# A change to a kernel

A Trainium2 kernel in raw Bass. Each change is traced through the code before it is run; then its result is given, and at the end why.

## The inputs

From the reference program:

~~~python
D_MODEL = 1024
BATCH = 1
SEQ = 256
DEPTH = 2
ATTN_HEAD_DIM = 64
ATTN_HEADS = D_MODEL // (2 * ATTN_HEAD_DIM)
ATTN_WIDTH = ATTN_HEADS * 2 * ATTN_HEAD_DIM
Q_BLOCK = 128
NUM_BUCKETS = 32
MAX_EXACT = NUM_BUCKETS // 2
MAX_DISTANCE = 128
SSD_D_INNER = 2 * D_MODEL
SSD_HEAD_DIM = 64
SSD_HEADS = SSD_D_INNER // SSD_HEAD_DIM
SSD_GROUPS = 4
SSD_D_STATE = 128
SSD_CONV = 4
SSD_CHUNK = 128
SSD_CONV_DIM = SSD_D_INNER + 2 * SSD_GROUPS * SSD_D_STATE
SSD_IN_DIM = 2 * SSD_D_INNER + 2 * SSD_GROUPS * SSD_D_STATE + SSD_HEADS
FFN_DIM = D_MODEL * 7 // 2
N_EXPERTS = 8
TOP_K = 2
NORM_EPS = 1e-6
kernel_name = "hybrid_diffattn_ssd_moe"
_drawn_inputs = setup_inputs
def setup_inputs(seed: int = 0) -> dict:
    key = jax.random.key(seed)
    ks = iter(jax.random.split(key, 40))
    n_even = (DEPTH + 1) // 2
    n_odd = DEPTH // 2
    def nrm(shape, scale):
        return jax.random.normal(next(ks), shape, jnp.float32) * scale
    def gain(shape):
        return 1.0 + nrm(shape, 0.02)
    dt0 = jnp.exp(jax.random.uniform(next(ks), (n_odd, SSD_HEADS), jnp.float32)
                  * (math.log(0.1) - math.log(0.001)) + math.log(0.001))
    dt_bias = dt0 + jnp.log(-jnp.expm1(-dt0))
    a_log = jnp.log(jax.random.uniform(next(ks), (n_odd, SSD_HEADS), jnp.float32, minval=1.0, maxval=16.0))
    return {
        "x": nrm((BATCH, SEQ, D_MODEL), 1.0),
        "rel_bias": nrm((NUM_BUCKETS, ATTN_HEADS), 0.5),
        "norm_mix": gain((DEPTH, D_MODEL)),
        "norm_ffn": gain((DEPTH, D_MODEL)),
        "attn_w_in": nrm((n_even, D_MODEL, 3 * ATTN_WIDTH), D_MODEL ** -0.5),
        "attn_q_gain": gain((n_even, ATTN_HEAD_DIM)),
        "attn_k_gain": gain((n_even, ATTN_HEAD_DIM)),
        "attn_lambda": nrm((n_even, 4, ATTN_HEAD_DIM), 0.1),
        "attn_subln": gain((n_even, 2 * ATTN_HEAD_DIM)),
        "attn_w_out": nrm((n_even, ATTN_WIDTH, D_MODEL), ATTN_WIDTH ** -0.5),
        "ffn_w_gate": nrm((n_even, D_MODEL, FFN_DIM), D_MODEL ** -0.5),
        "ffn_w_up": nrm((n_even, D_MODEL, FFN_DIM), D_MODEL ** -0.5),
        "ffn_w_down": nrm((n_even, FFN_DIM, D_MODEL), FFN_DIM ** -0.5),
        "ssd_w_in": nrm((n_odd, D_MODEL, SSD_IN_DIM), D_MODEL ** -0.5),
        "ssd_conv_w": nrm((n_odd, SSD_CONV, SSD_CONV_DIM), SSD_CONV ** -0.5),
        "ssd_conv_b": nrm((n_odd, SSD_CONV_DIM), 0.02),
        "ssd_dt_bias": dt_bias,
        "ssd_a_log": a_log,
        "ssd_d": gain((n_odd, SSD_HEADS)),
        "ssd_norm": gain((n_odd, SSD_D_INNER)),
        "ssd_w_out": nrm((n_odd, SSD_D_INNER, D_MODEL), SSD_D_INNER ** -0.5),
        "moe_router": nrm((n_odd, D_MODEL, N_EXPERTS), D_MODEL ** -0.5),
        "moe_w_gate": nrm((n_odd, N_EXPERTS, D_MODEL, FFN_DIM), D_MODEL ** -0.5),
        "moe_w_up": nrm((n_odd, N_EXPERTS, D_MODEL, FFN_DIM), D_MODEL ** -0.5),
        "moe_w_down": nrm((n_odd, N_EXPERTS, FFN_DIM, D_MODEL), FFN_DIM ** -0.5),
    }
def setup_inputs(seed=0):
    import zlib
    import numpy as np
    out = dict(_drawn_inputs(seed))
    spreads = {}
    factors = {}
    for name, (base, spread) in spreads.items():
        noise = np.random.default_rng([zlib.crc32(name.encode()), seed]).standard_normal(out[name].shape)
        drawn = base * np.exp(spread * noise) if base else spread * noise
        out[name] = __import__('jax').numpy.asarray(drawn.astype(out[name].dtype))
    for name, factor in factors.items():
        out[name] = (out[name] * factor).astype(out[name].dtype)
    return out
~~~

## The kernel

This version passes the check below. Parts that the changes do not touch are left out, as marked.

~~~python
import math
from contextlib import ExitStack
import numpy as np
import concourse.bass as bass
from concourse import mybir
F32 = mybir.dt.float32
F32R = mybir.dt.float32r
I32 = mybir.dt.int32
ALU = mybir.AluOpType
ACT = mybir.ActivationFunctionType
AX_X = mybir.AxisListType.X
P = 128
D = 1024
KD = D // P
T = 256
TT = T // P
HEADS = 8
HD = 64
# ... lines 19 to 21 left out
GROUPS = 4
# ... lines 23 to 46 left out
NORM_MIX, NORM_FFN, CONV_B, SSD_NORM, SUBLN, Q_GAIN, K_GAIN = 0, 16, 32, 56, 72, 73, 74
# ... lines 48 to 91 left out
class Banks:
# ... lines 93 to 95 left out
        self.at = {}
    def plan(self, name, bank, tile=None):
        self.at[name] = (bank, self.count[bank], self.fulls[bank], tile)
        self.count[bank] += 1
        self.fulls[bank] += tile is None
    def claim(self, pe, name):
        b, k = self.at[name][:2]
        if k:
            pe.wait_ge(self.free[b], k)
    def finish(self, ins, name):
        assert self.at[name][3] is None
        ins.then_inc(self.full[self.at[name][0]], 1)
# ... lines 108 to 113 left out
    def release(self, ins, name):
        ins.then_inc(self.free[self.at[name][0]], 1)
    def released(self, eng, name):
        b, k = self.at[name][:2]
        eng.wait_ge(self.free[b], k + 1)
# ... lines 119 to 144 left out
    tiles += [("ssd_b", 0), ("ssd_c", 0)] + [("ssd_x", t) for t in range(4)] + [("ssd_z", t) for t in range(4)]
    tiles += [("ssd_out", t) for t in range(4)]
# ... lines 147 to 150 left out
        tiles += [("gate", c), ("up", c)]
        if c:
            tiles.append(("down", c - 1))
    tiles.append(("down", NC_F - 1))
    return tiles
def hybrid_trunk(nc, x, rel_bias, norm_mix, norm_ffn, attn_w_in, attn_q_gain, attn_k_gain, attn_lambda,
# ... lines 157 to 166 left out
    with ExitStack() as ctx:
# ... lines 168 to 173 left out
        colB = sb("colB", [P, 80])
# ... lines 175 to 194 left out
        mem = sb("mem", [P, SLOT_AT + RING * SLOT])
        xT = mem[:, 0:HEAD].rearrange("p (k t) -> p k t", k=KD)
        sqT = mem[:, 4 * HEAD:5 * HEAD].rearrange("p (k t) -> p k t", k=KD)
        def slot_mem(s):
            return mem[:, SLOT_AT + s * SLOT:SLOT_AT + (s + 1) * SLOT]
        DENSE_SLOT = [4, 5, 6]
        EXPERT_SLOT = [3, 0, 1, 2, 4, 5, 6]
        def carve(spec, region, at, end):
            got = []
            for shape in spec:
                n = int(np.prod(shape))
                v = region[:, at:at + n]
                if len(shape) > 1:
                    names = " ".join("abc"[:len(shape)])
                    v = v.rearrange(f"p ({names}) -> p {names}", **{"abc"[i]: s for i, s in enumerate(shape)})
# ... lines 210 to 214 left out
        qT, kT, V, oT, bias, A, L, lam_in, st, sqb, rq = carve(
            [(HEADS, T), (HEADS, T), (TT, D), (HEADS, T), (HEADS, T), (2, 384), (2, 2 * 384), (4 * HD,), (2, 16),
             (2, 512), (2, 512)], *LAYER)
        hid, sg = carve([(2, 4 * T), (4, 512)], *LAYER)
        hid = hid.rearrange("p b (f t) -> p b f t", f=4)
        (xsT, BT, CT, xd, xw, Bn, cbm, stS, dec, eC, cvb, wdt, dtv, dta, da, acs, w0, alog, rg) = carve(
# ... lines 221 to 227 stand in the diff
        onehot, ubias = tables[0:BUCKETS + 1, 0:NDIST], tables[0:HEADS, 384:384 + NDIST]
        scratch = nc.dram_tensor("bias_by_distance", (HEADS, 512), F32).ap()
# ... lines 230 to 254 left out
        def C(name, n=P):
            a, b = CONSTS[name]
            return cst[0:n, a:b]
        bank = [ctx.enter_context(nc.psum_tensor(f"bank{b}", [P, 512], F32)) for b in range(8)]
# ... lines 259 to 262 left out
        def dense_tile_end(eng, tile):
            eng.wait_ge(w_used, 4 * DENSE[tile] + 4)
# ... lines 265 to 270 stand in the diff
        B.plan("rowsB", 4), B.plan("rowsA", 5), B.plan("dcol", 6), B.plan("ubias", 7)
        B.plan(("ms", 0), 6)
        for at in range(28):
            if at == BIAS_AT:
                for i in range(4):
                    B.plan(("bias", i), 4 + i % 2)
            if at in QK_MEAN_AT:
                for hf in range(2):
                    B.plan(("qk_ms", 2 * QK_MEAN_AT[at] + hf), QK_MEAN_BANK[QK_MEAN_AT[at]] + hf)
            if at in SCORES_AT:
                for m in range(2):
                    B.plan(("s", SCORES_AT[at], m), 4 + m)
# ... lines 283 to 288 left out
            if at % 4 == 0 and at < 24:
                t = at // 4
                for hf in range(2):
                    if t < 4:
                        B.plan(("qk", 2 * t + hf), 2 * (t % 2) + hf, ("attn_k" if t % 2 else "attn_q", t // 2))
                    else:
                        B.plan(("v", 2 * t - 8 + hf), 2 * (t % 2) + hf, ("attn_v", t - 4))
        for b in range(4):
            B.plan(("attn_acc", b), b, ("attn_out", 1) if b == 3 else None)
        B.plan(("ms", 1), 0)
        for c in range(NC_F):
            for hf in range(2):
                B.plan(("g", c, hf), 4 + hf, ("ffn_gate", c)), B.plan(("u", c, hf), 6 + hf, ("ffn_up", c))
# ... lines 302 to 318 stand in the diff
            B.plan(("ssd_acc", b), b, ("ssd_out", 3) if b == 3 else None)
        XNAT_BANK = {0: 5, 2: 6, 1: 7, 3: 0}
        B.plan("logits", 4)
        for i, b in XNAT_BANK.items():
            B.plan(("xnat", i), b)
        B.plan("rank", 2), B.plan("list0", 7)
        dense_uses = list(B.count)
        J = Banks(full, free, None)
        for c in range(NC_F):
            J.plan(("g", c), c % 2), J.plan(("hidT", c), 6)
        J.plan(("gather", 0), 1), J.plan(("gather", 1), 3)
        J.plan("list", 7)
# ... lines 331 to 368 left out
        taps_done = sem("taps_done")
# ... lines 370 to 381 left out
        xw_ready, arg1_ready, dec_ready, m_ready, ce_ready = (sem(n) for n in (
            "xw_ready", "arg1_ready", "dec_ready", "m_ready", "ce_ready"))
        cbm_ready = sem("cbm_ready")
        z_silu, gated, y_sq, y_rstd, y_ready = (sem(n) for n in ("z_silu", "gated", "y_sq", "y_rstd", "y_ready"))
# ... lines 386 to 425 left out
        def _(sp):
# ... lines 427 to 443 left out
            sp.dma_start(lam_in, attn_lambda.rearrange("o a d -> o (a d)").broadcast_to([P, 4 * HD])).then_inc(in_lam, 16)
# ... lines 445 to 451 left out
            def job_tiles(e, job, first):
                for m, (kind, c) in enumerate(ET):
# ... lines 454 to 458 left out
                    elif slot < 3:
                        sp.wait_ge(y_ready, GROUPS)
# ... lines 461 to 473 left out
        def _(pool):
# ... lines 475 to 490 left out
            nc.gpsimd.tensor_tensor(router[:, :, :], router[:, :, :],
                                    colB[:, NORM_FFN + KD:NORM_FFN + 2 * KD].unsqueeze(2).broadcast_to([P, KD, E]),
# ... lines 493 to 499 left out
            def scale_z(g):
                for hf in range(2):
                    B.released(pool, ("z", g, hf))
                    z_ = zr[:, 4 * g + 2 * hf:4 * g + 2 * hf + 2, :]
                    nc.gpsimd.tensor_tensor(z_, z_, rstd[:, 0:T].unsqueeze(1).broadcast_to([P, 2, T]),
# ... lines 505 to 510 stand in the diff
                nc.gpsimd.tensor_tensor(xw[:, g % 2, :].rearrange("p (h d) -> p h d", d=HD),
# ... lines 512 to 525 stand in the diff
            pool.dma_start(out[0].rearrange("(a p) n -> p a n", p=P), xnat[:, :, :]).then_inc(summed, 16)
            pool.wait_ge(token_rate, 1)
# ... lines 528 to 530 left out
            pool.wait_ge(w_used, WQ + 4 * EXPERT["gate", 2])
# ... lines 532 to 569 left out
        def _(pe):
            def mm(o, lhsT, rhs, start, stop, shared=False):
                return nc.tensor.matmul(o, lhsT, rhs, start=start, stop=stop, skip_group_check=shared)
# ... lines 573 to 603 left out
            def keep_busy(b, products, width=512, moving=cst):
                for _ in range(products):
                    mm(bank[b][:, 0:width], C("ident"), moving[:, 0:width], True, True)
            def project(tile, banks, q, fresh=None):
                if fresh and q == 0:
                    keep_busy(banks[0], 2)
                if fresh == 0 and q == 0:
                    keep_busy(banks[0], 3, 512, xin[:, 0, :])
                if fresh is not None:
                    pe.wait_ge(h_lo, 4 * fresh + q + 1)
                for j in range(2):
                    w = parts(tile, q, j)
                    k = 2 * q + j
                    for m in range(4):
                        last = three(bank[banks[m // 2]][:, (m % 2) * T:(m % 2 + 1) * T],
# ... lines 619 to 625 stand in the diff
                    act, n = row_input(tile)
                    if tile == ("ffn_down", NC_F - 1):
                        B.claim(pe, ("conv", 0))
# ... lines 629 to 634 stand in the diff
                            pe.wait_ge(o_lo, 2 * tile[1] + q // 2 + 1)
                    w = parts(tile, q, 0)
                    for m in range(KD):
                        b = m // 2
                        if first and q == 0 and m % 2 == 0:
                            B.claim(pe, (acc, b))
                        last = three(bank[b][:, (m % 2) * T:(m % 2 + 1) * T], [p[:, m * P:(m + 1) * P] for p in w],
                                     [act[:, part, q, :] for part in range(2)],
                                     first and q == 0 and m % 2 == 0, last_tile and q == 3 and m % 2 == 1)
                        if last_tile and q == 3 and m in (1, 3, 5):
                            B.finish(last, (acc, b))
                    last.then_inc(w_used, 1)
# ... lines 647 to 739 left out
            def step_products():
# ... lines 741 to 744 left out
                for tt in range(TT):
                    for k in range(KD):
                        last = mm(bank[1][:, tt * P:(tt + 1) * P], xT[:, k, tt * P:(tt + 1) * P],
                                  wdt[:, k, :].unsqueeze(1).broadcast_to([P, P // SH, SH]), k == 0, k == KD - 1)
                B.finish(last, "dt")
            def decay_products():
                B.claim(pe, "acs")
                pe.wait_ge(da_ready, 1)
                for c in range(TT):
                    mm(bank[2][:, c * SH:(c + 1) * SH], C("upto"), da[:, c, :], True, True)
                B.finish(mm(bank[2][:, 64:64 + SH], C("ones"), da[:, 0, :], True, True), "acs")
            def group_inputs(g):
                pe.wait_ge(conv_out, 4 + 2 * g + 2)
# ... lines 758 to 775 stand in the diff
                for q in range(4):
                    if t == 1 and q == 1:
                        mean_of_sum(2)
                    if t == 1 and q == 2:
                        step_products()
# ... lines 781 to 794 stand in the diff
                    for c in range(TT):
                        B.claim(pe, ("ab", g, half, c))
                        for q in range(4):
                            h = g * HPG + 4 * half + q
                            last = mm(bank[4 + 2 * half + c][:, q * P:(q + 1) * P],
# ... lines 800 to 812 stand in the diff
                        o = bank[1 + half][HD * (q % 2):HD * (q % 2 + 1), (q // 2) * T:(q // 2 + 1) * T]
                        ch = (4 * half + q) * HD
                        mm(o[:, 0:P], xd[:, g % 2, ch:ch + HD], dec[:, 2 * half, q * P:(q + 1) * P], True, True)
                        mm(o[:, P:T], xd[:, g % 2, 512 + ch:512 + ch + HD], dec[:, 2 * half + 1, q * P:(q + 1) * P],
# ... lines 817 to 832 stand in the diff
                B.released(pe, ("ssd_acc", b))
                for k in (2 * b, 2 * b + 1):
                    for tt in range(TT):
                        last = mm(bank[4][:, tt * P:(tt + 1) * P], xT[:, k, tt * P:(tt + 1) * P],
                                  router[:, k, :].unsqueeze(1).broadcast_to([P, P // E, E]),
                                  k == 0 and tt == 0, k == KD - 1 and tt == TT - 1, True)
            B.finish(last, "logits")
            for i in XNAT_BANK:
                B.claim(pe, ("xnat", i))
                for k in range(4):
                    last = nc.tensor.transpose(bank[XNAT_BANK[i]][:, k * P:(k + 1) * P],
                                               xT[:, 4 * (i % 2) + k, (i // 2) * P:(i // 2 + 1) * P], C("ident"))
                B.finish(last, ("xnat", i))
# ... lines 846 to 955 left out
        def _(act):
# ... lines 957 to 961 left out
            def logs_and_exps():
                nc.scalar.preload_act_table_set("natural_log_exp_and_others")
# ... lines 964 to 1055 left out
            def silu_gate(c):
                for hf in range(2):
                    B.released(act, ("g", c, hf))
                    fn(sg[:, 2 * (c % 2) + hf, :], sg[:, 2 * (c % 2) + hf, :], ACT.Silu).then_inc(gate_silu_done, 1)
# ... lines 1060 to 1065 left out
            def conv_first_tap(t, halves):
                for i in halves:
# ... lines 1068 to 1070 left out
                    for j in range(2):
                        blk = conv_block(i) + j
# ... lines 1073 to 1075 left out
            def conv_silu(k):
                act.wait_ge(taps_done, k + 1)
                dest = BT if k < 2 else CT if k < 4 else xsT
                at = 2 * k - (0 if k < 2 else 4 if k < 4 else 8)
                fn(dest[:, at:at + 2, :], cvb[:, k % 2, :], ACT.Silu).then_inc(conv_out, 1)
            def ssd_decays():
# ... lines 1082 to 1085 left out
                fn(dta[:, :, :], dta[:, :, :], ACT.Ln, bias=C("one")).then_inc(sp_ln, 1)
            def core(g):
                B.ready(act, ("state", g))
                if g >= 2:
                    B.ready(act, ("y", g - 2, 1))
                B.release(nc.scalar.copy(stS[:, g % 2, :], bank[1][:, :]), ("state", g))
                for half in range(2):
                    for c in range(TT):
                        if c == 0:
                            B.released(act, ("ab", g, half, 0))
                        else:
                            act.wait_ge(arg1_ready, 2 * g + half + 1)
                        fn(dec[:, 2 * half + c, :], dec[:, 2 * half + c, :], ACT.Exp).then_inc(dec_ready, 1)
                    B.ready(act, ("ab", g, half, 1))
                    if g:
                        B.ready(act, ("y", g - 1, half))
                    B.release(fn(eC[:, half, :], bank[4 + 2 * half + 1][:, :], ACT.Exp), ("ab", g, half, 1))
# ... lines 1103 to 1107 left out
            def gate_silu(groups):
                for g in groups:
                    act.wait_ge(z_scaled, 2 * g + 2)
                    fn(zr[:, 4 * g:4 * g + 4, :], zr[:, 4 * g:4 * g + 4, :], ACT.Silu).then_inc(z_silu, 1)
            def gated_squares(groups):
                for g in groups:
                    act.wait_ge(gated, g + 1)
                    fn(zr[:, 4 * g:4 * g + 4, :], xsT[:, 4 * g:4 * g + 4, :], ACT.Square).then_inc(y_sq, 1)
            def y_rms(g):
                B.ready(act, ("y_ms", g))
                if g >= 2:
                    act.wait_ge(y_ready, g - 1)
                B.release(fn(rg[:, g % 2, :], bank[4 + g][:, 0:T], ACT.Ln, bias=C("eps")), ("y_ms", g))
                B.released(act, ("y_ms", g))
# ... lines 1122 to 1127 stand in the diff
            def constant_columns():
                for name, dest, src in (("rowsB", colB[:, 16:ROWS_B], bank[4][:, 16:ROWS_B]),
# ... lines 1130 to 1133 left out
                    B.release(nc.scalar.copy(dest, src), name)
            B.ready(act, "mix")
            B.release(nc.scalar.copy(colB[:, 0:16], bank[2][:, 0:16]), "mix")
            B.released(act, "mix")
# ... lines 1138 to 1141 left out
            for n, (kind, t) in enumerate(DT):
# ... lines 1143 to 1159 left out
                if before == ("ssd_c", 0):
                    act.wait_ge(w0_arg, 1)
                    fn(w0, w0, ACT.Exp).then_inc(w0_ready, 1)
                    conv_silu(0)
# ... lines 1164 to 1183 stand in the diff
                    squares(0)
                if before == ("attn_out", 1):
                    raw_hi(1, 2)
                    raw_hi(1, 3)
                    squares(1)
                if before == ("ffn_down", NC_F - 1):
# ... lines 1190 to 1197 stand in the diff
                if (kind, t) == ("ffn_up", 0):
                    logs_and_exps()
                    token_rms(1, T + TT)
                    silu_gate(0)
                if (kind, t) == ("ssd_c", 0):
                    logs_and_exps()
# ... lines 1204 to 1210 left out
                    fn(small[:, 22:24], small[:, 20:22], ACT.Exp).then_inc(lam_exp, 1)
                if (kind, t) == ("ffn_down", NC_F - 2):
# ... lines 1213 to 1227 stand in the diff
                    B.release(nc.scalar.copy(xnat[:, i // 2, (i % 2) * 512:(i % 2 + 1) * 512], bank[b][:, :]), ("xnat", i))
                for tt in range(TT):
                    B.released(act, ("xnat", 2 * tt))
                    B.released(act, ("xnat", 2 * tt + 1))
# ... lines 1232 to 1234 left out
                chain.link(fn(squared, squared, ACT.Ln, bias=C("eps"), scale=1.0 / D))
# ... lines 1236 to 1281 left out
                        tile_finished(act, ("gate", c), job)
# ... lines 1283 to 1286 left out
                    if tile == ("gate", 0):
# ... lines 1288 to 1304 left out
        def _(dve):
            chain = Chain(dve, dve_step)
            link = chain.link
            V_ = nc.vector
            tt_, ts_, stt = V_.tensor_tensor, V_.tensor_scalar, V_.scalar_tensor_tensor
# ... lines 1310 to 1312 left out
            def bias_and_skip_tables():
                dve.wait_ge(in_const, 16)
                dve.wait_ge(in_misc, 16 * N_MISC)
                V_.memset(relb[BUCKETS:BUCKETS + 1, :], MASKED).then_inc(relb_set, 1)
                ts_(small[0:SH, 0:16], C("pair_of", SH), small[0:SH, 16:17], None, ALU.mult).then_inc(relb_set, 1)
# ... lines 1318 to 1326 left out
            def per_token(out, src):
                return tt_(out, src, rstd[:, 0:T].unsqueeze(1).broadcast_to([P, 2, T]), ALU.mult)
            def two(v):
                return v.rearrange("p (a t) -> p a t", a=2)
# ... lines 1331 to 1392 left out
            def attention(at):
# ... lines 1394 to 1427 left out
                if at in O_SCALE_AT:
# ... lines 1429 to 1436 left out
                    V_.tensor_copy(small[:, 31:32], small[:, 24:25]).then_inc(o_ready, 1)
# ... lines 1438 to 1467 left out
            def decays():
# ... lines 1469 to 1471 left out
                stt(out=da[:, :, :], in0=dtv[:, :, :], scalar=-1.0,
                    in1=alog[:, 0, :].unsqueeze(1).broadcast_to([P, TT, SH]), op0=ALU.mult,
                    op1=ALU.mult).then_inc(da_ready, 1)
            def decay_sums():
                B.ready(dve, "acs")
                link(V_.tensor_copy(acs[:, :, :], bank[2][:, 0:TT * SH].rearrange("p (c h) -> p c h", c=TT)))
                link(tt_(w0, bank[2][:, 64:64 + SH], acs[:, 0, :], ALU.subtract))
                B.release(V_.tensor_copy(small[:, 30:31], small[:, 24:25]), "acs")
                V_.tensor_copy(small[:, 31:32], small[:, 24:25]).then_inc(w0_arg, 1)
            def conv_scale(i):
                dve.wait_ge(rstd_ready, 3)
# ... lines 1483 to 1489 stand in the diff
                    sh = 3 - tap
                    for j in range(2):
                        blk = conv_block(i) + j
                        o = cvb[:, i % 2, j * T + sh:(j + 1) * T]
                        last = stt(out=o, in0=xr[:, i % 2, j * T:(j + 1) * T - sh],
                                   scalar=colA[:, 24 * tap + blk:24 * tap + blk + 1], in1=o, op0=ALU.mult, op1=ALU.add)
                    if tap < 2:
                        link(last)
                last.then_inc(taps_done, 1)
            def core_inputs(g):
                for c in range(TT):
                    B.ready(dve, ("xn", g, c))
# ... lines 1502 to 1508 stand in the diff
                        B.ready(dve, ("cb", g))
# ... lines 1510 to 1521 stand in the diff
                        if g and c == 0:
                            B.ready(dve, ("y", g - 1, half))
                        for q in range(4):
                            h = g * HPG + 4 * half + q
                            last = ts_(dec[:, 2 * half + c, q * P:(q + 1) * P],
                                       bank[4 + 2 * half + c][:, q * P:(q + 1) * P], acs[:, c, h:h + 1], 0.0,
                                       ALU.subtract, ALU.min)
                        if c == 0:
                            B.release(last, ("ab", g, half, 0))
                        else:
                            last.then_inc(arg1_ready, 1)
                dve.wait_ge(cbm_ready, g + 1)
                for half in range(2):
                    for c in range(TT):
                        dve.wait_ge(dec_ready, 4 * g + 2 * half + c + 1)
                        o = dec[:, 2 * half + c, :].rearrange("p (h l) -> p h l", l=P)
                        tt_(o, o, cbm[:, g % 2, c * P:(c + 1) * P].unsqueeze(1).broadcast_to([P, 4, P]),
                            ALU.mult).then_inc(m_ready, 1)
            def skip(g):
                for half in range(2):
                    B.ready(dve, ("y", g, half))
                    for j in range(2):
                        blk = 4 * g + 2 * half + j
                        last = stt(out=xsT[:, blk, :], in0=xsT[:, blk, :], scalar=dcol[:, blk:blk + 1],
                                   in1=bank[1 + half][:, j * T:(j + 1) * T], op0=ALU.mult, op1=ALU.add)
                    B.release(last, ("y", g, half))
            def gate(groups):
                for g in groups:
                    dve.wait_ge(z_silu, g + 1)
                    for half in range(2):
# ... lines 1552 to 1568 stand in the diff
            split(0, 0)
            raw_lo(0, 1)
            split(0, 1)
            for n, (kind, t) in enumerate(DT):
# ... lines 1573 to 1581 left out
                if before in (("attn_out", 1), ("ffn_down", NC_F - 1)):
                    acc = "attn_acc" if before[0] == "attn_out" else "ffn_acc"
                    for b in range(3):
                        residual(acc, b)
                    raw_lo(DENSE_NORM[before], 0)
                    residual(acc, 3)
# ... lines 1588 to 1591 left out
                    hidden(before[1])
                if before == ("ffn_gate", 1):
# ... lines 1594 to 1614 stand in the diff
                split(n, 3)
                if n == 0:
                    raw_lo(0, 3)
# ... lines 1618 to 1626 stand in the diff
                    gate_scale(0)
                if before == ("ffn_up", 0):
                    hidden(0)
                if (kind, t) == ("ssd_c", 0):
                    conv_scale(0)
                    conv_scale(1)
                    conv_taps(0)
# ... lines 1634 to 1641 left out
                if (kind, t) == ("ffn_down", NC_F - 2):
                    hidden_lo(NC_F - 1)
# ... lines 1644 to 1657 stand in the diff
                hi, lo = (wsplit[:, EXPERT_BUFFER[q], part, :].rearrange("p (k n) -> p k n", n=w.shape[2])
                          for part in range(2))
                tt_(lo, quarter(w, q), hi.bitcast(F32), ALU.subtract).then_inc(w_lo, 1)
            first_lo(0)
            for b in range(4):
                residual("ssd_acc", b)
# ... lines 1664 to 1667 left out
            B.release(V_.tensor_copy(lg_, bank[4][:, 0:TT * P].rearrange("p (t e) -> p t e", e=P)[:, :, 0:E]), "logits")
            B.released(dve, "logits")
# ... lines 1670 to 1700 left out
            def pass_places():
# ... lines 1702 to 1704 left out
                V_.tensor_copy(flag[:, 1:2], flag[:, 0:1]).then_inc(flag_ready, 1)
# ... lines 1706 to 1723 left out
            def combined_weights():
# ... lines 1725 to 1731 left out
                V_.memset(this_weight, 0.0).then_inc(this_ready, 1)
                V_.tensor_copy(cj[:, :, 0:1], C("token").unsqueeze(2)).then_inc(table_ready, 1)
# ... lines 1734 to 1744 left out
            def first_list():
                B.ready(dve, "list0")
                V_.tensor_copy(this_rate, bank[7][0:SLOTS, JOBS + 1:JOBS + 2]).then_inc(rate_ready, 1)
# ... lines 1748 to 1750 left out
                V_.tensor_copy(small[:, 31:32], small[:, 24:25]).then_inc(list_ready, 1)
            def take_rate(job):
                dve.wait_ge(list_ready, job + 1)
                V_.tensor_copy(this_rate, next_rate).then_inc(rate_ready, 1)
# ... lines 1755 to 1762 left out
            def take_list(job):
# ... lines 1764 to 1766 left out
                V_.tensor_copy(this_weight, next_weight).then_inc(this_ready, 1)
            def next_list(job):
# ... lines 1769 to 1773 left out
                V_.tensor_copy(next_weight, bank[7][0:SLOTS, bass.ds(job + 2, 1)]).then_inc(free[7], 1)
                job_released(dve, "list", job)
                V_.tensor_copy(small[:, 31:32], small[:, 24:25]).then_inc(list_ready, 1)
# ... lines 1777 to 1820 left out
                    if tile == ("gate", 1):
# ... lines 1822 to 1856 left out
~~~

## The check

Each version is built for the chip and then run in the instruction-level simulator with its race detector on. The run must end, and the outputs must be finite and agree with the reference within bounds. A version can fail by a data race, a semaphore race, a deadlock, NaN or inf, wrong values, a read of memory that it has not written, or a refusal by the build. The simulator fills memory that was never written with NaN and refuses most reads of bytes that still belong to an earlier tile.

## Change 1, to the kernel above

~~~diff
--- before.py
+++ after.py
@@ -221,7 +221,7 @@
             [(16, T), (4, T), (4, T), (2, 2 * 512), (2, 512), (2, P), (2, 2 * P), (2, 512), (4, 512), (2, 512),
              (2, 512), (KD, SH), (TT, SH), (TT, SH), (TT, SH), (TT, SH), (SH,), (2, SH), (2, T)], *LAYER)
         zr = slot_mem(3).rearrange("p (b t) -> p b t", b=16)
-        xr = dec[:, 0:2, :]
+        xr = slot_mem(3)[:, 3072:4096].rearrange("p (b n) -> p b n", b=2)
         xin = slot_mem(3)[:, 0:TT * D].rearrange("p (a b) -> p a b", a=TT)
         hankel = slot_mem(3)[:, TT * D:SLOT].rearrange("p (h t) -> p h t", h=HEADS)
         AT = slot_mem(3)[:, 0:HEADS * 384].rearrange("p (h n) -> p h n", h=HEADS)
@@ -265,6 +265,7 @@
         B = Banks(full, free, dense_tile_end)
         DENSE_NORM = {("attn_out", 1): 1, ("ffn_down", NC_F - 1): 2}
         CONV_TILES = [("ssd_b", 0), ("ssd_c", 0)] + [("ssd_x", t) for t in range(4)]
+        CORE_AT = {("ssd_x", 3): 0, ("ssd_z", 0): 1, ("ssd_z", 1): 2, ("ssd_z", 2): 3}
         B.plan("mix", 2)
         for i in range(4):
             B.plan(("x", i), 4 + i)
@@ -302,17 +303,21 @@
         for b in range(4):
             B.plan(("ffn_acc", b), b, ("ffn_down", NC_F - 1) if b == 3 else None)
         B.plan(("ms", 2), 0), B.plan("dt", 1), B.plan("acs", 2)
-        for i in range(12):
+        for i in range(10):
             B.plan(("conv", i), 4 + i % 4, CONV_TILES[i // 2])
         for g in range(GROUPS):
-            B.plan(("xn", g, 0), 1), B.plan(("cb", g), 0), B.plan(("xn", g, 1), 2)
-            B.plan(("z", g, 0), 0, ("ssd_z", g)), B.plan(("z", g, 1), 3, ("ssd_z", g))
+            B.plan(("xn", g, 0), 7), B.plan(("cb", g), 6), B.plan(("xn", g, 1), 4 if g else 1)
+            if g:
+                B.plan(("z", g - 1, 0), 0, ("ssd_z", g - 1)), B.plan(("z", g - 1, 1), 3, ("ssd_z", g - 1))
+            else:
+                B.plan(("conv", 10), 0, CONV_TILES[5]), B.plan(("conv", 11), 3, CONV_TILES[5])
             B.plan(("state", g), 1)
             for half in range(2):
                 for c in range(TT):
                     B.plan(("ab", g, half, c), 4 + 2 * half + c)
             for half in range(2):
                 B.plan(("y", g, half), 1 + half)
+        B.plan(("z", 3, 0), 0, ("ssd_z", 3)), B.plan(("z", 3, 1), 3, ("ssd_z", 3))
         for g in range(GROUPS):
             B.plan(("y_ms", g), 4 + g)
         for b in range(4):
@@ -505,6 +510,8 @@
                                             ALU.mult).then_inc(z_scaled, 1)
             pool.wait_ge(w0_ready, 1)
             for g in range(GROUPS):
+                if g >= 2:
+                    scale_z(g - 2)
                 B.released(pool, ("xn", g, 0))
                 if g >= 2:
                     B.ready(pool, ("state", g - 2))
@@ -512,14 +519,13 @@
                                         xd[:, g % 2, 0:512].rearrange("p (h d) -> p h d", d=HD),
                                         w0[:, g * HPG:(g + 1) * HPG].unsqueeze(2).broadcast_to([P, HPG, HD]),
                                         ALU.mult).then_inc(xw_ready, 1)
-                if g:
-                    scale_z(g - 1)
                 for half in range(2):
                     B.released(pool, ("ab", g, half, 1))
                     nc.gpsimd.tensor_tensor(eC[:, half, :].rearrange("p (h l) -> p h l", l=P),
                                             eC[:, half, :].rearrange("p (h l) -> p h l", l=P),
                                             CT[:, g, P:T].unsqueeze(1).broadcast_to([P, 4, P]),
                                             ALU.mult).then_inc(ce_ready, 1)
+            scale_z(GROUPS - 2)
             scale_z(GROUPS - 1)
             for i in XNAT_BANK:
                 B.released(pool, ("xnat", i))
@@ -619,7 +625,7 @@
                                      [p[:, m * P:(m + 1) * P] for p in w], [h2[:, part, k, :] for part in range(2)],
                                      k == 0 and m % 2 == 0, k == KD - 1 and m % 2 == 1)
                 last.then_inc(w_used, 1)
-            def down(acc, tile, first, last_tile):
+            def down(acc, tile, first, last_tile, between=None):
                 if acc == "attn_acc":
                     act = in2[2 * tile[1]]
                 else:
@@ -629,6 +635,8 @@
                         keep_busy(4, 2)
                     pe.wait_ge(in_lo, n + 1)
                 for q in range(4):
+                    if between:
+                        between(q)
                     if acc == "attn_acc":
                         attention(24 + 4 * tile[1] + q)
                         if q % 2 == 0:
@@ -758,18 +766,16 @@
                 for c in range(TT):
                     B.claim(pe, ("xn", g, c))
                     for b in range(4):
-                        last = nc.tensor.transpose(bank[1 + c][:, b * P:(b + 1) * P],
+                        last = nc.tensor.transpose(bank[B.at["xn", g, c][0]][:, b * P:(b + 1) * P],
                                                    xsT[:, 4 * g + b, c * P:(c + 1) * P], C("ident"))
                     B.finish(last, ("xn", g, c))
                     if c == 0:
                         B.claim(pe, ("cb", g))
                         for cc in range(TT):
-                            mm(bank[0][:, cc * P:(cc + 1) * P], BT[:, g, cc * P:(cc + 1) * P],
+                            mm(bank[6][:, cc * P:(cc + 1) * P], BT[:, g, cc * P:(cc + 1) * P],
                                CT[:, g, cc * P:(cc + 1) * P], True, True)
-                        B.finish(nc.tensor.transpose(bank[0][:, T:T + P], BT[:, g, 0:P], C("ident")), ("cb", g))
-            for t, tile in enumerate(CONV_TILES):
-                if tile == CONV_TILES[-1]:
-                    group_inputs(0)
+                        B.finish(nc.tensor.transpose(bank[6][:, T:T + P], BT[:, g, 0:P], C("ident")), ("cb", g))
+            for t, tile in enumerate(CONV_TILES[:-1]):
                 banks = (4 + (2 * t) % 4, 5 + (2 * t) % 4)
                 for hf in range(2):
                     B.claim(pe, ("conv", 2 * t + hf))
@@ -781,14 +787,14 @@
                     if t == 2 and q == 0:
                         decay_products()
                     project(tile, banks, q, 2 if t == 0 else None)
-            for g in range(GROUPS):
-                if g:
-                    group_inputs(g)
+            for tile, g in CORE_AT.items():
+                group_inputs(g)
                 for hf in range(2):
-                    B.claim(pe, ("z", g, hf))
+                    B.claim(pe, ("z", g - 1, hf) if g else ("conv", 10 + hf))
                 for q in range(2):
-                    project(("ssd_z", g), (0, 3), q)
+                    project(tile, (0, 3), q)
                 B.claim(pe, ("state", g))
+                B.released(pe, ("cb", g))
                 pe.wait_ge(xw_ready, g + 1)
                 B.finish(mm(bank[1][:, :], Bn[:, g % 2, :], xw[:, g % 2, :], True, True), ("state", g))
                 for half in range(2):
@@ -800,13 +806,11 @@
                                       da[:, c, h:h + 1].broadcast_to([P, P]), C("upto"), True, True)
                         B.finish(last, ("ab", g, half, c))
                 for q in range(2, 4):
-                    project(("ssd_z", g), (0, 3), q)
+                    project(tile, (0, 3), q)
                 B.released(pe, ("xn", g, 1))
                 B.released(pe, ("state", g))
                 for half in range(2):
                     B.claim(pe, ("y", g, half))
-                    if g == 0 and half == 0:
-                        keep_busy(1, 3)
                     pe.wait_ge(m_ready, 4 * g + 2 * half + 2)
                     pe.wait_ge(ce_ready, 2 * g + half + 1)
                     for q in range(4):
@@ -817,16 +821,27 @@
                            True, False)
                         last = mm(o[:, P:T], stS[:, g % 2, ch:ch + HD], eC[:, half, q * P:(q + 1) * P], False, True)
                     B.finish(last, ("y", g, half))
-            for g in range(GROUPS):
+            def mean_of_group(g):
                 B.claim(pe, ("y_ms", g))
-                if g == 3:
-                    keep_busy(7, 5)
                 pe.wait_ge(y_sq, g + 1)
                 for b in range(4):
                     last = mm(bank[4 + g][:, 0:T], C("mean_g"), zr[:, 4 * g + b, :], b == 0, b == 3)
                 B.finish(last, ("y_ms", g))
+            for hf in range(2):
+                B.claim(pe, ("z", 3, hf))
+            for q in range(4):
+                if q == 0:
+                    mean_of_group(0)
+                if q == 3:
+                    mean_of_group(1)
+                project(("ssd_z", 3), (0, 3), q)
+            def later_means(q):
+                if q == 1:
+                    mean_of_group(2)
+                if q == 2:
+                    mean_of_group(3)
             for g in range(GROUPS):
-                down("ssd_acc", ("ssd_out", g), g == 0, g == 3)
+                down("ssd_acc", ("ssd_out", g), g == 0, g == 3, later_means if g == 1 else None)
             pe.wait_ge(router_ready, 1)
             B.claim(pe, "logits")
             for b in range(4):
@@ -1122,6 +1137,8 @@
                 fn(rg[:, g % 2, :], rg[:, g % 2, :], ACT.Exp, scale=-0.5).then_inc(y_rstd, 1)
             def y_hi(g):
                 act.wait_ge(y_ready, g + 1)
+                if g in (1, 2):
+                    dense_tile_end(act, ("ssd_z", 3))
                 if g == 3:
                     dense_tile_end(act, ("ssd_out", 0))
                 input_hi(("ssd_out", g), xsT[:, 4 * g:4 * g + 4, :])
@@ -1164,20 +1181,21 @@
                 if before in CONV_TILES:
                     i = CONV_TILES.index(before)
                     if i:
+                        if i == 5:
+                            nc.scalar.preload_act_table(ACT.Silu)
                         conv_silu(2 * i - 1)
                         conv_first_tap(i, (2 * i, 2 * i + 1))
+                        if i == 5:
+                            logs_and_exps()
                 if before[0] == "ssd_z":
                     copy_z(before[1])
-                if before == ("ssd_z", GROUPS - 1):
-                    gate_silu([GROUPS - 1])
-                    logs_and_exps()
+                if before == ("ssd_z", 0):
+                    nc.scalar.preload_act_table(ACT.Silu)
+                    conv_silu(10)
+                if before == ("ssd_z", 2):
                     y_rms(0)
-                    gated_squares([GROUPS - 1])
-                    for g in range(1, GROUPS):
-                        y_rms(g)
-                        y_hi(g - 1)
-                if before == ("ssd_out", 0):
-                    y_hi(GROUPS - 1)
+                if before == ("ssd_z", 3):
+                    y_hi(1)
                 split(n, 3)
                 if n == 0:
                     raw_hi(0, 3)
@@ -1190,8 +1208,27 @@
                     raw_hi(2, 2)
                     raw_hi(2, 3)
                     squares(2)
+                if before == ("ssd_z", 2):
+                    gated_squares([1])
+                if before == ("ssd_z", 3):
+                    nc.scalar.preload_act_table(ACT.Silu)
+                    gate_silu([2, 3])
+                if before == ("ssd_out", 0):
+                    y_rms(2)
                 attention(4 * n + 1)
                 split(n + 1, 0)
+                if before == ("ssd_z", 0):
+                    conv_silu(11)
+                    logs_and_exps()
+                if before == ("ssd_z", 1):
+                    nc.scalar.preload_act_table(ACT.Silu)
+                    gate_silu([0, 1])
+                    logs_and_exps()
+                if before == ("ssd_z", 2):
+                    y_hi(0)
+                if before == ("ssd_out", 0):
+                    y_hi(2)
+                    y_rms(3)
                 if n == 0:
                     constant_columns()
                     token_rms(0, T + TT)
@@ -1213,15 +1250,21 @@
                     hidden_hi(NC_F - 1)
                 if (kind, t) == ("ssd_c", 0):
                     ssd_decays()
-                if before in CONV_TILES and before != ("ssd_b", 0):
+                if before in CONV_TILES[1:-1]:
                     conv_silu(2 * CONV_TILES.index(before))
-                if (kind, t) == ("ssd_z", 0):
-                    conv_silu(11)
-                if kind == "ssd_z":
-                    core(t)
-                    if t == GROUPS - 1:
-                        gate_silu(range(t))
-                        gated_squares(range(t))
+                if (kind, t) == ("ssd_x", 3):
+                    logs_and_exps()
+                if (kind, t) in CORE_AT:
+                    core(CORE_AT[kind, t])
+                if before == ("ssd_z", 1):
+                    gated_squares([0])
+                if before == ("ssd_z", 2):
+                    y_rms(1)
+                if before == ("ssd_z", 3):
+                    gated_squares([2, 3])
+                    logs_and_exps()
+                if before == ("ssd_out", 0):
+                    y_hi(3)
             def router_turns():
                 for i, b in XNAT_BANK.items():
                     B.ready(act, ("xnat", i))
@@ -1483,7 +1526,7 @@
                 B.ready(dve, ("conv", i))
                 if i >= 2:
                     dve.wait_ge(taps_done, i - 1)
-                B.release(per_token(two(xr[:, i % 2, :]), two(bank[4 + i % 4][:, :])), ("conv", i))
+                B.release(per_token(two(xr[:, i % 2, :]), two(bank[B.at["conv", i][0]][:, :])), ("conv", i))
             def conv_taps(i):
                 dve.wait_ge(conv_first, i + 1)
                 for tap in range(3):
@@ -1502,7 +1545,7 @@
                     if g >= 2 and c == 0:
                         B.ready(dve, ("y", g - 2, 1))
                     B.release(tt_(xd[:, g % 2, c * 512:(c + 1) * 512].rearrange("p (h d) -> p h d", d=HD),
-                                  bank[1 + c][:, :].rearrange("p (h d) -> p h d", d=HD),
+                                  bank[B.at["xn", g, c][0]][:, :].rearrange("p (h d) -> p h d", d=HD),
                                   dtv[:, c, g * HPG:(g + 1) * HPG].unsqueeze(2).broadcast_to([P, HPG, HD]), ALU.mult),
                               ("xn", g, c))
                     if c == 0:
@@ -1510,12 +1553,10 @@
                         if g >= 2:
                             B.ready(dve, ("state", g - 2))
                         tt_(cbm[:, g % 2, :].rearrange("p (c l) -> p c l", l=P),
-                            bank[0][:, 0:T].rearrange("p (c l) -> p c l", l=P),
+                            bank[6][:, 0:T].rearrange("p (c l) -> p c l", l=P),
                             C("upto").unsqueeze(1).broadcast_to([P, TT, P]), ALU.mult).then_inc(cbm_ready, 1)
-                        B.release(V_.tensor_copy(Bn[:, g % 2, :], bank[0][:, T:T + P]), ("cb", g))
+                        B.release(V_.tensor_copy(Bn[:, g % 2, :], bank[6][:, T:T + P]), ("cb", g))
             def core(g):
-                if g == 0:
-                    dve.wait_ge(taps_done, 12)
                 for half in range(2):
                     for c in range(TT):
                         B.ready(dve, ("ab", g, half, c))
@@ -1552,17 +1593,14 @@
                         B.released(dve, ("y", g, half))
                     tt_(xsT[:, 4 * g:4 * g + 4, :], xsT[:, 4 * g:4 * g + 4, :], zr[:, 4 * g:4 * g + 4, :],
                         ALU.mult).then_inc(gated, 1)
-            def ssd_norm_groups():
-                for g in range(GROUPS):
-                    dve.wait_ge(y_rstd, g + 1)
-                    for b in range(4):
-                        blk = 4 * g + b
-                        last = stt(out=xsT[:, blk, :], in0=xsT[:, blk, :],
-                                   scalar=colB[:, SSD_NORM + blk:SSD_NORM + blk + 1], in1=rg[:, g % 2, :],
-                                   op0=ALU.mult, op1=ALU.mult)
-                    last.then_inc(y_ready, 1)
-                    if g:
-                        y_lo(g - 1)
+            def ssd_norm(g):
+                dve.wait_ge(y_rstd, g + 1)
+                for b in range(4):
+                    blk = 4 * g + b
+                    last = stt(out=xsT[:, blk, :], in0=xsT[:, blk, :],
+                               scalar=colB[:, SSD_NORM + blk:SSD_NORM + blk + 1], in1=rg[:, g % 2, :],
+                               op0=ALU.mult, op1=ALU.mult)
+                last.then_inc(y_ready, 1)
             def y_lo(g):
                 input_lo(("ssd_out", g), xsT[:, 4 * g:4 * g + 4, :])
             raw_lo(0, 0)
@@ -1594,21 +1632,18 @@
                     hidden_lo(0)
                 if before[0] == "ffn_down" and before[1] < NC_F - 2:
                     hidden_lo(before[1] + 1)
-                if before in CONV_TILES:
+                if before in CORE_AT:
+                    skip(CORE_AT[before])
+                if before in CONV_TILES[1:-1]:
                     i = CONV_TILES.index(before)
-                    if i:
-                        conv_scale(2 * i)
-                        conv_scale(2 * i + 1)
-                        conv_taps(2 * i)
-                if before[0] == "ssd_z":
-                    skip(before[1])
-                if kind == "ssd_z" and t:
-                    core_inputs(t)
-                if before == ("ssd_z", GROUPS - 1):
-                    gate([GROUPS - 1])
-                    ssd_norm_groups()
-                if before == ("ssd_out", 0):
-                    y_lo(GROUPS - 1)
+                    conv_scale(2 * i)
+                    conv_scale(2 * i + 1)
+                if (kind, t) in CORE_AT:
+                    core_inputs(CORE_AT[kind, t])
+                if before in CONV_TILES[1:-1]:
+                    conv_taps(2 * i)
+                if before == ("ssd_z", 3):
+                    ssd_norm(1)
                 if before in (("attn_out", 1), ("ffn_down", NC_F - 1)):
                     raw_lo(DENSE_NORM[before], 2)
                 scores(4 * n + 1)
@@ -1618,9 +1653,24 @@
                     sum_squares(0)
                 if before in (("attn_out", 1), ("ffn_down", NC_F - 1)):
                     raw_lo(DENSE_NORM[before], 3)
+                if before == ("ssd_z", 0):
+                    conv_taps(11)
+                if before == ("ssd_z", 1):
+                    gate([0])
+                if before == ("ssd_z", 2):
+                    ssd_norm(0)
+                if before == ("ssd_z", 3):
+                    y_lo(1)
+                if before == ("ssd_out", 0):
+                    ssd_norm(2)
                 attention(4 * n + 1)
                 scores(4 * n + 2)
                 split(n + 1, 0)
+                if before == ("ssd_z", 2):
+                    y_lo(0)
+                if before == ("ssd_out", 0):
+                    y_lo(2)
+                    ssd_norm(3)
                 if before in (("attn_out", 1), ("ffn_down", NC_F - 1)):
                     sum_squares(DENSE_NORM[before])
                 if (kind, t) == ("ffn_up", 0):
@@ -1644,14 +1694,22 @@
                 if (kind, t) == ("ssd_c", 0):
                     decays()
                     conv_taps(1)
-                if before in CONV_TILES and before != ("ssd_b", 0):
+                if before in CONV_TILES[1:-2]:
                     conv_taps(2 * CONV_TILES.index(before) + 1)
-                if (kind, t) == CONV_TILES[-1]:
-                    core_inputs(0)
-                if kind == "ssd_z":
-                    core(t)
-                    if t == GROUPS - 1:
-                        gate(range(t))
+                if (kind, t) in CORE_AT:
+                    core(CORE_AT[kind, t])
+                if (kind, t) == ("ssd_x", 3):
+                    conv_scale(10)
+                    conv_taps(9)
+                    conv_scale(11)
+                if before == ("ssd_x", 3):
+                    conv_taps(10)
+                if before == ("ssd_z", 1):
+                    gate([1])
+                if before == ("ssd_z", 3):
+                    gate([2, 3])
+                if before == ("ssd_out", 0):
+                    y_lo(3)
             def first_lo(q):
                 w = expert_landed(dve, ET[0], 0)
                 dve.wait_ge(w_hi, WQ + q + 1)
~~~

### Trace

1. Hunks in order.
 - `xr` moves from `dec[:, 0:2, :]` to slot 3, columns 3072:4096.
 - `CORE_AT` is new: `ssd_x 3`→0, `ssd_z 0`→1, `ssd_z 1`→2, `ssd_z 2`→3.
 - Plans: conv 10/11 go to banks 0/3, `xn` to 7 and 4 (1 for g=0), `cb` to 6; z moves one group later.
 - Pool: `scale_z(g-2)` runs at the head of g≥2, and the last two after the loop.
 - PE: `down` gains `between`; `group_inputs` reads planned banks; the core loop runs over `CORE_AT`; `released(cb)` is added; two `keep_busy` calls go; means move inside `ssd_z 3` and `ssd_out 1`.
 - ACT: `y_hi` gains a wait for groups 1 and 2; SiLU, square, rms and `y_hi` calls are spread over iterations, with table preloads.
 - DVE: conv banks come from the plan; `taps_done, 12` goes; `ssd_norm_groups` becomes `ssd_norm(g)`; calls are reordered.

2. `xr` bytes. `zr` is 16 blocks over one slot, and `z_` is multiplied by a `[P, 2, T]` operand, so SLOT is 16·256 = 4096. `xr` is 2×512 and fits. It covers `zr` blocks 12..15, group 3 only. Could `copy_z(3)` hit live `xr`? The last reader is `conv_taps(11)`, in DVE iteration `ssd_z 1`. `conv_silu(11)` waits `taps_done` 12, `group_inputs(3)` waits `conv_out` 12, and the `ssd_z 3` products come later on PE. `copy_z(3)` needs those products, so it is ordered. `hankel` (2048:4096) belongs to the attention phase, long before; `AT` ends at 3072.

3. Since `dec` no longer aliases `xr`, is removing `dve.wait_ge(taps_done, 12)` safe? That wait protected `xr` alone in the printed code. `core(0)` writes `dec`; taps 9..11 touch `xr`, now in slot 3, and `cvb`, a separate carve entry.

4. `xr` reuse. `conv_scale(10)` waits `taps_done` 9; taps 0..8 have been issued by then (8 precedes `core(0)`). `conv_taps(9)` follows, then `conv_scale(11)` waits 10. DVE order of taps is 0,1,…,8,9,10,11, matching the `k + 1` of `conv_silu`. Tap 8 itself waits `conv_first` 9, so ACT's first-tap read is covered too. The body of `conv_first_tap` is left out.

5. Plan against PE order, bank by bank.
 - Bank 7: conv 7, xn(0,0), ab(0,1,1), xn(1,0), ab(1,1,1)…, y_ms 3.
 - Bank 6: conv 6, cb 0, ab(0,1,0), cb 1….
 - Bank 4: conv 8, ab(0,0,0), xn(1,1), ab(1,0,0)…, y_ms 0.
 - Bank 1: dt, xn(0,1), state 0, y(0,0), state 1….
 - Bank 0: ms 2, conv 10, z 0, z 1, z 2, z 3, then ssd_acc 0. Bank 3 has the same shape.

 PE claims occur in that order. `fulls` counts only untiled uses; conv and z carry a tile and are awaited by `w_used`. PE project order x0..x3, z0..z3 equals the tile list. Each increment of `free[b]` is serialized by the next claim, so no count is met by the wrong release.

6. Is each bank number consistent? Transposes use `bank[B.at["xn", g, c][0]]`, as does the DVE read; cb products and both DVE reads use `bank[6]`; conv reads use the plan. `project(tile, (0, 3), q)` writes banks 0/3 for x3 and z. `Bn` is now protected on PE by `B.released(pe, ("cb", g))`; without it the state product would lack order, because bank 1 alone no longer implies it. That line closes it.

7. Deadlock, first core (iteration `ssd_x 3`). `group_inputs(0)` needs `conv_out` 6: `conv_silu(5)` ran in iteration x2. DVE: scales 8 and 9, `core_inputs(0)`, taps 8, the last split, `core(0)`. ACT: silu 7, first taps 8/9, split, silu 8, `core(0)`. Tap 8 needs only ACT's earlier first taps, and silu 8 only tap 8. PE claims conv 10 after ms 2, and ab bank 4 after scale 8. `conv_scale(10)` waits for the end of x3, whose last two quarters precede the y products and need no later DVE work. It finishes.

8. Middle (iterations z0, z1). Group 1 needs `conv_out` 8: silu 6 in x2, silu 7 in x3. Iteration z0: ACT silu 9 waits `taps_done` 10, that is taps 9, issued after `core(0)`; DVE's `skip(0)` needs PE's y(0), which needs `m_ready` from the completed `core(0)`. Taps 10 end DVE's z0. Iteration z1: `copy_z(0)`, silu 10, split, silu 11; DVE does `core_inputs(2)`, split, then taps 11. `core_inputs(2)` needs `conv_out` 10, already reached. PE's group 3 needs 12, reached in z1. No cycle.

9. Pool and gates, z2. ACT `gate_silu([0, 1])` waits `z_scaled` 4. Pool reaches `scale_z(1)` at the head of g=3, before it waits for xn(3,0); it needs `copy_z(1)`, which ACT issued earlier in z2. DVE `gate([0])` waits `z_silu` 1. PE's z2 quarters and state 3 depend on `skip(2)` and `core_inputs(3)`, both before that gate. Squares 0 follow ACT's `core(3)`, so `gated` and `y_sq` go up in order 0, 1, 2, 3.

10. Norms. In z3, ACT `y_rms(0)` waits mean 0, placed before z3's first quarter; it needs `y_sq` 1, set in z2, and bank 4 released by `core(3)`. Mean 1 precedes z3's quarter 3 and needs squares 1, which ACT issues after split 3 and `y_rms(0)`. `y_rms(1)` follows. In iteration out0: `y_hi(1)`, `gate_silu([2, 3])` with `z_scaled` 8 from the two pool calls after its loop, then `gate([2, 3])` and both squares. In out1: mean 2 at q 1, `y_rms(2)`, `ssd_norm(2)`, `y_hi(2)`; mean 3 at q 2, `y_rms(3)`, `ssd_norm(3)`, `y_hi(3)`. `rg[0]` reuse is guarded by `y_ready` ≥ 1, `rg[1]` by ≥ 2. The counts close if the left-out `split` has room for one quarter ahead.

11. Accumulation bits. Means write banks 6 and 7 while ssd_out accumulates in 0..3; the Trainium skill's PSUM page confines a first matmul's clearing to its own bank and written quadrants. In x3/z, while banks 0/3 stay open the state, ab and mean products use bank 1 and banks 4 to 7, so no open group is cleared.

12. `y_hi(0)` now runs before z3 ends. Does its destination share the `h2` that z3 still reads? `input_hi`, `in2` and `h2` placement are left out. The added wait names groups 1 and 2 for z3, and group 3 waits out0, consistent with group 0's own buffer; it cannot be settled here. `y_lo` follows the hi part.

13. Tables. `logs_and_exps` follows the SiLU batches before Ln/Exp in x3, z0, z1, z2 and out0. Whether `preload_act_table` is used elsewhere is not shown; nothing printed speaks against it. The removed `keep_busy` calls wrote only scratch before a start product.

14. Weighing. No printed line gives a race, a miscount or a cycle. The riskiest new access is `xr` inside `zr` group 3, closed by `pe.wait_ge(conv_out, 4 + 2 * g + 2)` at g=3. What remains is the unseen buffer of `y_hi(0)` and the unseen split depth. The forecast is a pass.

Verdict before the run: it passes the check (chance of passing: 79 in 100).

### Result

The version passed the check. It also gave the right result on a Trainium2 chip.

## Why change 1 passed

A near version failed with a data race:

~~~text
RaceCondition: Single-core race (core 0)
READ(mem) without proper synchronization with prior op WRITE(mem) which is DVE instruction #493, but this READ is only synchronized with DVE instructions through #491.
Prior Instruction I-11464 : DVE TensorCopy out=[dt.float32@mem_set+11392:[[34816, 128], [1, 128]]] in=[dt.float32@bank6_set+256:[[512, 128], [1, 128]]]  update:S[free6]++1
[cut]
~~~

From that version to this one:

~~~diff
--- before.py
+++ after.py
@@ -795,4 +795,5 @@
                     project(tile, (0, 3), q)
                 B.claim(pe, ("state", g))
+                B.released(pe, ("cb", g))
                 pe.wait_ge(xw_ready, g + 1)
                 B.finish(mm(bank[1][:, :], Bn[:, g % 2, :], xw[:, g % 2, :], True, True), ("state", g))
~~~

The weakest place is `Bn`. DVE copies it out of the `("cb", g)` bank, and PE reads it in the `("state", g)` product.

In the kernel before the change, cb was planned on bank 0, with `("z", g, 0)` next on that bank. `B.claim(pe, ("z", g, hf))` therefore waited for the cb release before the state product.

Change 1 moves cb to bank 6, whose next user is `("ab", g, 1, 0)`, that is, c = 0 of half 1. PE claims it only after the state product. For g ≥ 1 the state claim on bank 1 waits for `("y", g - 1, 0)`, and `xw_ready` implies only the `xd` multiply that releases `("xn", g, 0)`. For g = 0, `("xn", 0, 1)` also sits on bank 1, and DVE issues its release after the copy.

`B.released(pe, ("cb", g))` restores the order directly. Without it the near version raced: the printed TensorCopy reads `bank6_set+256`, 128 wide, and updates `free6`, which is the `Bn` copy. The message does not name the reader, likely the state product. "Through #491" against #493 fits the issue order `xd` multiply, `cbm` product, `Bn` copy (likely).

The rule, from code and message: a read of what another engine wrote needs a wait that covers its writer. The near version on a chip: not run.

The trace in hindsight. Step 6 decided it: it names `B.released(pe, ("cb", g))` as the order between the `Bn` copy and the state product.

Its reason is false: "because bank 1 alone no longer implies it". Before the change bank 1 held `("xn", g, 0)` ahead of the state, and DVE releases that before the `Bn` copy, so bank 1 did not imply it; the bank 0 claim for z did. After the change bank 1 does imply it for g = 0, through `("xn", 0, 1)`.

Step 14 ranked `xr` as riskiest; the near run points to `Bn`.

Steps 4, 10 and 12 leaned on left-out lines (`conv_first_tap`, the split depth, buffer placement). The pass settles these for the simulator's schedule, and the chip gave the right result.

To carry over. When a PSUM tile moves to another bank, check which later claims on the old bank also ordered a reader of the SBUF copy made from that tile, and whether an explicit wait now replaces them.
